# A change to a kernel

A Trainium2 kernel in raw Bass. Each change is traced through the code before it is run; then its result is given, and at the end why.

## The inputs

From the reference program:

~~~python
D_MODEL = 1024
BATCH = 1
SEQ = 512
DEPTH = 1
CHUNK = 64
N_MEM = 256
HEAD_DIM = 64
FOX_HEADS = 8
CHUNK_HEADS = 8
FOX_WIDTH = FOX_HEADS * HEAD_DIM
CHUNK_WIDTH = CHUNK_HEADS * HEAD_DIM
IN_COLS = 3 * FOX_WIDTH + FOX_HEADS + 3 * CHUNK_WIDTH
Q_BLOCK = 128
LEFT_CHUNKS = 8
REL_CLIP = 128
NUM_REL = CHUNK + REL_CLIP
MEM_HEADS = 4
MEM_HEAD_DIM = D_MODEL // MEM_HEADS
D_FF = -(-8 * D_MODEL // 768) * 256
EPS = 1e-6
NEG_INF = -1e30
N_MIXERS = 3
ATTN_GROUPS = ((128, 1), (512, 4), (2048, 16))
ATTN_N_GROUPS = len(ATTN_GROUPS)
ATTN_HEADS_PER_GROUP = 8
ATTN_HEAD_DIM = 64
ATTN_BLOCK = 128
ATTN_GROUP_WIDTH = ATTN_HEADS_PER_GROUP * ATTN_HEAD_DIM
ATTN_IN_WIDTH = ATTN_N_GROUPS * 3 * ATTN_GROUP_WIDTH
CONV_CHANNELS = D_MODEL
CONV_WIDTH = 31
HGRN_EXPAND = 128
HGRN_HEADS = D_MODEL // HGRN_EXPAND
HGRN_KEY_DIM = HGRN_HEADS * HGRN_EXPAND
HGRN_HEAD_V = D_MODEL // HGRN_HEADS
HGRN_VALUE_DIM = HGRN_HEADS * HGRN_HEAD_V
HGRN_CHUNK = 64
FFN_HIDDEN = 2816
def setup_inputs(seed=0):
    out = dict(first_inputs(seed))
    for name, value in second_inputs(seed + 1).items():
        if name != "x":
            out[name + "_2"] = value
    return out
def setup_inputs(seed=0):
    import zlib
    import numpy as np
    out = dict(_drawn_inputs(seed))
    spreads = {}
    factors = {'mixer_norm_2': 8.0,
     'ffn_norm_2': 6.859,
     'attn_q_gain_2': 8.0,
     'attn_k_gain_2': 8.0,
     'ffn_conv_b_2': 7.098}
    for name, (base, spread) in spreads.items():
        noise = np.random.default_rng([zlib.crc32(name.encode()), seed]).standard_normal(out[name].shape)
        drawn = base * np.exp(spread * noise) if base else spread * noise
        out[name] = __import__('jax').numpy.asarray(drawn.astype(out[name].dtype))
    for name, factor in factors.items():
        out[name] = (out[name] * factor).astype(out[name].dtype)
    return out
~~~

## The kernel

This version passes the check below. Parts that the changes do not touch are left out, as marked.

~~~python
import concourse.bass as bass
from concourse import mybir
from contextlib import ExitStack
S = 512
D = 1024
KT = D // 128
N_MEM = 256
HEADS = 8
HW = 512
N_REL = 192
D_FF = 2816
FT = D_FF // 128
IN_COLS = 3080
EPS = 1e-6
NEG = -1e30
CHUNK = 2048
CREDIT = 4
# ... lines 18 to 47 left out
        self.before = i * (per * gemm.signals) + (gemm.signal0 + o * gemm.signals)
# ... lines 49 to 51 left out
        self.last = self.last_of_gemm and gemm.name == GEMMS[-1][0]
def over_chunks(eng, gemm, body):
# ... lines 54 to 56 left out
    turns = gemm.chunks // 2 - odd
# ... lines 58 to 64 left out
def two_blocks_kernel(nc, A, out):
    F, R = mybir.dt.float32, mybir.dt.float32r
    ALU, ACT, AX = mybir.AluOpType, mybir.ActivationFunctionType, mybir.AxisListType
    ds = bass.ds
# ... lines 69 to 91 left out
    with ctx:
        def sb(name, shape, dt=F):
            return ctx.enter_context(nc.sbuf_tensor(name, shape, dt))
        def sem(name):
            return ctx.enter_context(nc.semaphore(name))
        raw = sb("raw", [128, 2, CHUNK])
        w_hi = sb("w_hi", [128, 2, CHUNK], R)
        w_lo = sb("w_lo", [128, 2, CHUNK], R)
        a_hi = sb("a_hi", [128, KT, S], R)
        a_lo = sb("a_lo", [128, KT, S], R)
        x_t = sb("x_t", [128, KT, S])
# ... lines 103 to 111 stand in the diff
        rstd = sb("rstd", [128, S])
        vec = sb("vec", [128, 3 * 128])
        gate_bias = sb("gate_bias", [8, 1])
        eps = sb("eps", [128, 1])
        row_sq = sb("row_sq", [128, 8])
        row_std = sb("row_std", [128, 8])
        row_rstd = sb("row_rstd", [128, 8])
        neg_max = sb("neg_max", [128, 4])
        row_sum = sb("row_sum", [128, 4])
        row_recip = sb("row_recip", [128, 4])
        mod4 = sb("mod4", [128, 4])
        ps = ctx.enter_context(nc.psum_tensor("ps", [128, 8, 512], F))
        rel_dram = nc.dram_tensor("rel_dram", [HEADS, 640], F, kind="Internal").ap()
        def region(start, *shape):
            n = 1
            for d in shape:
                n *= d
            ap = arena[:, start:start + n]
            if len(shape) == 2:
                ap = ap.rearrange("p (a b) -> p a b", b=shape[1])
            return ap
        def flat(start, n):
            return arena[:, ds(start, n)]
        def pair_of_hidden(c):
            return flat(c * (2 * S), 2 * S).rearrange("p (a n) -> p a n", a=2)
        QK_1, V_1, REL, HEADS_1, Y_1, MEM_K, MEM_V, MEM_Q, V_2 = (
            0, 8192, 12288, 16384, 0, 8192, 10240, 0, 12288)
        qk_1 = region(0, 16, S)
# ... lines 140 to 145 stand in the diff
        y_1 = region(0, KT, S)
        mem_tok = region(4096, 2, D)
        mem_t = region(6144, KT, N_MEM)
        mem_k = region(8192, KT, N_MEM)
        mem_v = region(10240, 2, D)
        mem_q = region(0, KT, S)
        mem_q_pad = region(12288, 4, S)
        hidden = region(0, FT, S)
        y_ffn = region(12288, KT, S)
        gate_act = region(16384, 2, S)
        conv = region(17408, 4, S)
        qk_2 = region(0, 24, S)
        v_2 = region(12288, 12, HW)
# ... lines 159 to 170 stand in the diff
        x_flat = x_t[:, :, :].rearrange("p k n -> p (k n)")
        raw_loaded = [sem("raw_loaded_0"), sem("raw_loaded_1")]
        weights_hi = sem("weights_hi")
        weights_split = sem("weights_split")
        tile_done = sem("tile_done")
        freed = {"act": sem("freed_by_act"), "dve": sem("freed_by_dve")}
        x_loaded, mem_loaded, vec_loaded = sem("x_loaded"), sem("mem_loaded"), sem("vec_loaded")
        rel_loaded, rel_stored, rel_spread = sem("rel_loaded"), sem("rel_stored"), sem("rel_spread")
        out_stored = [sem("out_stored_0"), sem("out_stored_1")]
        const_step, const_ready, mask_step, mask_ready = (
# ... lines 181 to 187 stand in the diff
        q_padded = sem("q_padded")
        pad_cleared = sem("pad_cleared")
        row_step, heads_scaled = sem("row_step"), sem("heads_scaled")
        silu_done = sem("silu_done")
        hidden_written, hidden_hi, hidden_split = sem("hidden_written"), sem("hidden_hi"), sem("hidden_split")
        conv_base, conv_tap = sem("conv_base"), sem("conv_tap")
        dil_sq, dil_mean, dil_std, dil_rstd, dil_written = (
            sem(n) for n in ("dil_sq", "dil_mean", "dil_std", "dil_rstd", "dil_written"))
        x_block2, x_final = sem("x_block2"), sem("x_final")
        freed_down = sem("freed_down")
        out_turned, out_copied = sem("out_turned"), sem("out_copied")
        class Norm:
            def __init__(self, n):
                self.sq, self.mean, self.std, self.rstd, self.value, self.hi, self.ready = (
                    sem(f"{n}_{s}") for s in ("sq", "mean", "std", "rstd", "value", "hi", "ready"))
        norms = {n: Norm(n) for n in ("mix_pre", "mix_post", "mem_kv_pre", "mem_pre", "mem_post",
                                      "ffn_pre", "ffn_post", "mixer_2", "ffn_2")}
        class Turn:
            def __init__(self, n):
                self.turned, self.hi, self.read = sem(f"{n}_turned"), sem(f"{n}_hi"), sem(f"{n}_read")
        turns = {n: Turn(n) for n in ("x", "mem", "mix", "memo", "dil")}
# ... lines 209 to 213 left out
        class Units:
# ... lines 215 to 218 left out
            def last(self, p):
                return isinstance(p, int) and p == self.pairs - 1
            def padded(self, p, half):
                return p * (2 * self.pads) + (self.pads0 + (half + 1) * self.pads)
            def keys(self, u):
                return (u % 4 + 1) * 128
            def scores(self, u):
                return ps[:, 4 + u % 2, 0:self.keys(u)]
            def turned(self, u):
# ... lines 228 to 247 left out
        class Heads64(Units):
            def __init__(self, base, pads0, pads, q, v, out):
                super().__init__(base, pads0, pads, 4, 64)
                self.q, self.v, self.to = q, v, out
            def pad(self, dve, p, half):
                rows = slice(64 * half, 64 * half + 64)
# ... lines 254 to 270 stand in the diff
                return flat(p * 128 + (HEADS_1 + u % 4 * D + self.to + u // 4 * 64), 64)
        class MemoryHeads(Units):
            def keys(self, u):
                return N_MEM
            def pad(self, dve, p, half):
                dve.tensor_scalar(mem_q_pad[:, 2 * half:2 * half + 2, :],
                                  flat(p * (4 * S) + (MEM_Q + half * 2 * S), 2 * S).rearrange("p (a n) -> p a n", a=2),
                                  0.0625, None, ALU.mult).then_inc(q_padded, 1)
            def score(self, pe, p, u):
                half, i = u // 4, u % 4
                for k in range(2):
                    last = pe.matmul(self.scores(u), mem_q_pad[:, 2 * half + k, i * 128:(i + 1) * 128],
# ... lines 283 to 289 left out
        class DilatedHeads(Units):
            def keys(self, u):
                return 768
            def scores(self, u):
                b = 4 * (1 - u % 2)
                return ps[:, b:b + 2, :].rearrange("p b n -> p (b n)")[:, 0:768]
            def turned(self, u):
# ... lines 297 to 299 left out
            def pad(self, dve, p, half):
                rows = slice(64 * half, 64 * half + 64)
                for g in range(3):
                    dve.tensor_scalar(q_pad_2[rows, 3 * half + g, :], arena[rows, ds(p * S + 8 * g * S, S)], 0.125, None,
                                      ALU.mult).then_inc(q_padded, 1)
# ... lines 305 to 317 stand in the diff
            def out(self, p, u):
                return flat(p * S + (u % 4 * 128 + u // 4 * 64), 64)
        FOX = Heads64(CREDIT, 0, 2, 0, 0, 0)
        CHUNKED = Heads64(CREDIT + 32, 16, 1, 8, 4, HW)
        MEMORY = MemoryHeads(CREDIT + 64, 24, 1, 2, 256)
        DILATED = DilatedHeads(CREDIT + 80, 28, 3, 4, 64)
        block = ctx.enter_context(nc.Block())
        @block.sync
        def _(sp):
            def load_chunk(ch):
                sp.wait_ge(weights_split, ch.g + (CREDIT - 1))
# ... lines 329 to 340 left out
            for b in range(4):
                sp.dma_start(x_tok[:, b, :], A["x"][0, b * 128:(b + 1) * 128, :]).then_inc(x_loaded, 16)
            for name, *_ in GEMMS:
                over_chunks(sp, G[name], load_chunk)
            for b in range(4):
                sp.wait_ge(out_copied, b + 1)
                sp.dma_start(out[0, b * 128:(b + 1) * 128, :], out_tok[:, b % 2, :]).then_inc(out_stored[b % 2], 16)
            for b in range(2):
                sp.wait_ge(out_stored[b], 32)
# ... lines 350 to 383 stand in the diff
            def load_vectors():
                def rows(name, v):
                    n, at = v.shape[0] // 128, VEC[name]
                    act.dma_start(vec_rows[at % 128:at % 128 + n, at // 128, :],
                                  v.rearrange("(a n) -> a n", n=128)).then_inc(vec_loaded, 16)
                act.wait_ge(vec_cleared, 1)
                for name, key in (("mix_pre", "g_mix_pre"), ("mix_post", "g_mix_post"), ("mem_pre", "g_mem_pre"),
# ... lines 391 to 393 left out
                    rows(name, A[key][0])
                for tap in range(3):
                    rows(f"tap{tap}", A["ffn_conv_w_2"][0, tap])
                for name, key in (("q_gain", "attn_q_gain_2"), ("k_gain", "attn_k_gain_2")):
                    for half in range(2):
# ... lines 399 to 407 stand in the diff
                act.wait_ge(raw_loaded[ch.next_slot], ch.next_loads)
                if not ch.first:
                    act.wait_ge(tile_done, ch.before)
                act.activation(w_hi[:, ch.next_slot, :], raw[:, ch.next_slot, :], ACT.Copy).then_inc(weights_hi, 1)
# ... lines 412 to 418 left out
            def std_of(norm, tokens=S):
                act.wait_ge(norm.mean, KT)
                act.activation(std[:, 0:tokens], ps[:, 4, 0:tokens], ACT.Sqrt, bias=eps[:, :]).then_inc(norm.std, 1)
            def operand_hi(norm, tokens=S):
                for k in range(KT):
                    act.wait_ge(norm.value, k + 1)
                    act.activation(a_hi[:, k, 0:tokens], normed[:, k % 2, 0:tokens], ACT.Copy).then_inc(norm.hi, 1)
            def turned_hi(turn, tiles, gain, columns):
                for f in range(tiles):
                    act.wait_ge(turn.turned, f + 1)
                    act.activation(columns(a_hi, f), ps[:, 4 + f % 4, :].rearrange("p (r j) -> p r j", r=4),
                                   ACT.Identity, scale=1.0 if gain is None else gain(f)).then_inc(turn.hi, 1)
# ... lines 431 to 437 left out
            def feature_tiles(dst, first=0, tokens=S):
                return lambda ch, j, src: act.activation(
                    arena[:, ds(ch.c * (2 * tokens) + (dst + (first + j) * tokens), tokens)], src[:, 0:tokens], ACT.Copy)
            def token_tiles(dst, first):
                return lambda ch, j, src: act.activation(
                    dst[:, first + 2 * j:first + 2 * j + 2, ds(ch.c * 256, 256)],
                    src.rearrange("p (b n) -> p b n", b=2), ACT.Copy)
# ... lines 445 to 450 stand in the diff
                               accum_out=row_sum[:, u % 4:u % 4 + 1]).then_inc(probs_done, 1)
            def attention(units):
                units.pipeline(act, lead=lambda p, u: exps(units, p, u))
            act.sem_inc(freed["act"], CREDIT)
            act.sem_inc(probs_done, CREDIT)
            load_vectors()
            squares_of(norms["mix_pre"], x_t, ready=(turns["x"].read, 1))
            std_of(norms["mix_pre"])
            act.wait_ge(raw_loaded[0], 32)
            act.activation(w_hi[:, 0, :], raw[:, 0, :], ACT.Copy).then_inc(weights_hi, 1)
            operand_hi(norms["mix_pre"])
            z, e, u_ = probs[0:8, 0, 0:S], probs[0:8, 1, 0:S], probs_t[0:8, 0, 0:S]
# ... lines 463 to 468 stand in the diff
            act.wait_ge(gate_step, 1)
# ... lines 470 to 475 stand in the diff
            tiles_out("chunk_v", token_tiles(v_1, 4))
            attention(FOX)
            attention(CHUNKED)
            squares_of(norms["mem_kv_pre"], mem_t, N_MEM, ready=(turns["mem"].read, 1))
            std_of(norms["mem_kv_pre"], N_MEM)
            act.wait_ge(heads_done, CREDIT + 64)
            for b in range(4):
                for half in range(2):
# ... lines 484 to 486 left out
                    act.activation(squares[:, n % 2, :], heads_1[:, b, half * HW:(half + 1) * HW], ACT.Square,
                                   accum_out=row_sq[:, n:n + 1]).then_inc(row_step, 1)
            act.wait_ge(row_step, 8)
            act.activation(row_std[:, :], row_sq[:, :], ACT.Sqrt, scale=1.0 / HW, bias=eps[:, :]).then_inc(row_step, 1)
# ... lines 491 to 493 left out
            for k in range(KT):
                act.wait_ge(norms["mem_kv_pre"].value, k + 1)
                act.activation(a_hi[:, k, 0:N_MEM], mem_t[:, k, :], ACT.Copy).then_inc(norms["mem_kv_pre"].hi, 1)
# ... lines 497 to 513 left out
            def gate(ch):
                split_hi(ch)
                act.wait_ge(tile_done, ch.before + 1)
                act.wait_ge(hidden_written, ch.c + (CREDIT - 1))
                act.activation(gate_act[:, ch.o, :], ps[:, 2 * ch.o, :], ACT.Silu).then_inc(silu_done, 1)
            def rows_hi(ch):
                if not ch.last:
                    split_hi(ch)
                if not ch.last_of_gemm:
                    to = 2 * ((ch.o + 1) % 2)
                    act.activation(a_hi[:, to:to + 2, :], pair_of_hidden(ch.c + 1), ACT.Copy).then_inc(hidden_hi, 1)
            def first_rows_hi(gemm, written):
# ... lines 526 to 534 stand in the diff
            squares_of(norms["ffn_post"], y_ffn, ready=(freed_down, 1))
            std_of(norms["ffn_post"])
            squares_of(norms["mixer_2"], x_t, ready=(norms["ffn_post"].ready, 1))
            std_of(norms["mixer_2"])
            operand_hi(norms["mixer_2"])
            with act.Fori(0, 3) as grp:
                for c in range(6):
                    ch = Chunk(G["dil_in"], grp, 6, c)
                    split_hi(ch)
                    if c < 4:
                        for j in range(2):
                            t, n = 2 * c + j, 8 * grp + (2 * c + j)
                            act.wait_ge(tile_done, ch.before + (j + 1))
                            act.wait_ge(dil_mean, n - 1 + CREDIT)
                            act.activation(squares[:, t % 2, :], ps[:, t % 4, :], ACT.Square).then_inc(dil_sq, 1)
                            act.wait_ge(dil_mean, n + 1 + CREDIT)
                            act.wait_ge(dil_rstd, n + CREDIT)
                            act.activation(std[:, :], ps[:, 4 + t % 2, :], ACT.Sqrt, bias=eps[:, :]).then_inc(dil_std, 1)
# ... lines 553 to 561 left out
            def conv_gate(ch):
                split_hi(ch)
                for j in range(2):
                    act.wait_ge(tile_done, ch.before + (j + 1))
                    act.wait_ge(hidden_written, ch.c + (2 * CREDIT + FT - 1))
                    act.activation(conv[:, 2 * ch.o + j, :], ps[:, (ch.o * 2 + j) % 4, :], ACT.Identity,
                                   bias=vcol("conv_b", ch.c + j * FT), scale=vcol("tap2", ch.c + j * FT))\
# ... lines 569 to 575 left out
        def _(dve):
# ... lines 577 to 584 left out
            def operand(name, src, used, permute=False):
# ... lines 586 to 598 left out
                for k in range(KT):
# ... lines 600 to 602 left out
                    dve.tensor_tensor(a_lo[:, k, :], normed[:, k % 2, :], a_hi[:, k, :].bitcast(F),
                                      ALU.subtract).then_inc(norm.ready, 1)
            def residual(name, y):
                norm = norms[name]
                def value(k):
                    dve.scalar_tensor_tensor(out=y[:, k, :], in0=y[:, k, :], scalar=vcol(name, k), in1=rstd[:, :],
                                             op0=ALU.mult, op1=ALU.mult).then_inc(norm.value, 1)
                value(0)
                for k in range(KT):
# ... lines 612 to 614 left out
                    dve.tensor_tensor(x_t[:, k, :], x_t[:, k, :], y[:, k, :], ALU.add).then_inc(norm.ready, 1)
            def turned_lo(turn, tiles, gain, columns):
                for f in range(tiles):
# ... lines 618 to 620 left out
                    if gain is None:
                        dve.tensor_tensor(columns(a_lo, f), src, hi, ALU.subtract).then_inc(turn.read, 1)
                    else:
                        dve.scalar_tensor_tensor(out=columns(a_lo, f), in0=src, scalar=gain(f), in1=hi,
                                                 op0=ALU.mult, op1=ALU.subtract).then_inc(turn.read, 1)
            def splits(name):
                over_chunks(dve, G[name], split_lo)
            def pad(units, p, half):
                units.pad(dve, p, half)
            def lead(units):
                def f(p, u):
# ... lines 632 to 637 stand in the diff
                        pad(units, p + 1, u // 4)
                return f
            def turned_out(units):
                def f(p, u):
                    n = units.number(p, u)
                    dve.wait_ge(turned, n + 1)
                    dve.wait_ge(values_done, n - 1)
                    dve.tensor_copy(probs_t[:, u % 2, 0:units.keys(u)], units.turned(u)).then_inc(turned_read, 1)
                return f
            def heads_out(units):
                def f(p, u):
                    n = units.number(p, u)
                    dve.wait_ge(probs_done, n + 1)
                    dve.reciprocal(row_recip[:, u % 4:u % 4 + 1], row_sum[:, u % 4:u % 4 + 1]).then_inc(recip_done, 1)
                    dve.wait_ge(recip_done, n + 1)
                    dve.wait_ge(values_done, n + 1)
                    dve.tensor_scalar(units.out(p, u), ps[:, 2 + u % 2, 0:units.width], row_recip[:, u % 4:u % 4 + 1],
                                      None, ALU.mult).then_inc(heads_done, 1)
# ... lines 656 to 661 left out
            dve.memset(eps[:, :], EPS).then_inc(const_ready, 1)
# ... lines 663 to 670 left out
            for s in (max_done, turned_read, recip_done, heads_done):
                dve.sem_inc(s, CREDIT)
            for f in range(KT):
                dve.wait_ge(turns["x"].turned, f + 1)
                dve.tensor_copy(x_t[:, f, :], ps[:, 4 + f % 4, :]).then_inc(turns["x"].read, 1)
# ... lines 676 to 686 left out
            dve.wait_ge(gate_step, 2)
            dve.tensor_scalar(u_, e, 1.0, None, ALU.add).then_inc(gate_step, 1)
            dve.wait_ge(gate_step, 4)
            dve.tensor_scalar(r, u_, -1.0, None, ALU.add).then_inc(gate_step, 1)
            dve.wait_ge(gate_step, 5)
            dve.tensor_tensor(r, e, r, ALU.subtract).then_inc(gate_step, 1)
            dve.reciprocal(w, u_).then_inc(gate_step, 1)
            dve.wait_ge(gate_step, 7)
            dve.tensor_tensor(r, r, w, ALU.mult).then_inc(gate_step, 1)
            dve.wait_ge(gate_step, 8)
            dve.tensor_tensor(r, r, ln, ALU.add).then_inc(gate_step, 1)
            dve.wait_ge(gate_step, 9)
# ... lines 699 to 717 stand in the diff
                dve.wait_ge(turns["mem"].turned, f + 1)
                dve.tensor_copy(mem_t[:, f, :], ps[:, 4 + f % 4, 0:N_MEM]).then_inc(turns["mem"].read, 1)
            rstd_of(norms["mem_kv_pre"], N_MEM)
            for k in range(KT):
                dve.scalar_tensor_tensor(out=mem_t[:, k, :], in0=mem_t[:, k, :], scalar=vcol("mem_kv_pre", k),
                                         in1=rstd[:, 0:N_MEM], op0=ALU.mult, op1=ALU.mult)\
# ... lines 724 to 727 left out
            for b in range(4):
                for half in range(2):
                    n = 2 * b + half
                    part = heads_1[:, b, half * HW:(half + 1) * HW]
                    dve.tensor_scalar(part, part, row_rstd[:, n:n + 1], None, ALU.mult).then_inc(heads_scaled, 1)
# ... lines 733 to 736 left out
            for k in range(KT):
                dve.wait_ge(norms["mem_kv_pre"].hi, k + 1)
                dve.tensor_tensor(a_lo[:, k, 0:N_MEM], mem_t[:, k, :], a_hi[:, k, 0:N_MEM].bitcast(F),
                                  ALU.subtract).then_inc(norms["mem_kv_pre"].ready, 1)
            rstd_of(norms["mix_post"])
# ... lines 742 to 747 stand in the diff
            dve.wait_ge(freed["act"], CREDIT + G["mem_q"].freed_end)
            attention(MEMORY)
            turned_lo(turns["memo"], KT, None, straight)
            splits("mem_o")
            rstd_of(norms["mem_post"])
# ... lines 753 to 755 left out
            def gated(ch):
# ... lines 757 to 759 left out
                dve.tensor_tensor(arena[:, ds(ch.c * S, S)], gate_act[:, ch.o, :],
                                  ps[:, 2 * ch.o + 1, :], ALU.mult).then_inc(hidden_written, 1)
                dve.wait_ge(hidden_written, ch.c + (CREDIT + 1))
                dve.sem_inc(freed["dve"], 2)
            def rows_lo(ch, base):
                if not ch.last:
                    split_lo(ch)
                if not ch.last_of_gemm:
                    to = 2 * ((ch.o + 1) % 2)
                    dve.wait_ge(hidden_hi, ch.c + (base + 2))
                    dve.tensor_tensor(a_lo[:, to:to + 2, :], pair_of_hidden(ch.c + 1),
                                      a_hi[:, to:to + 2, :].bitcast(F), ALU.subtract).then_inc(hidden_split, 1)
            def first_rows_lo(base):
                dve.wait_ge(hidden_hi, base + 1)
                dve.tensor_tensor(a_lo[:, 0:2, :], hidden[:, 0:2, :], a_hi[:, 0:2, :].bitcast(F),
                                  ALU.subtract).then_inc(hidden_split, 1)
            over_chunks(dve, G["ffn_up"], gated)
            first_rows_lo(0)
# ... lines 778 to 792 stand in the diff
                for c in range(6):
                    ch = Chunk(G["dil_in"], grp, 6, c)
                    split_lo(ch)
                    for j in range(2):
                        if c < 4:
                            t, n = 2 * c + j, 8 * grp + (2 * c + j)
                            dve.wait_ge(dil_std, n + 1)
                            dve.wait_ge(freed["dve"], ch.freed + (j + CREDIT))
                            dve.reciprocal(rstd[:, :], std[:, :]).then_inc(dil_rstd, 1)
                            dve.wait_ge(dil_rstd, n + 1 + CREDIT)
                            dve.scalar_tensor_tensor(
                                out=arena[:, ds(n * S, S)], in0=ps[:, t % 4, :],
                                scalar=vcol("q_gain" if c < 2 else "k_gain", grp), in1=rstd[:, :],
                                op0=ALU.mult, op1=ALU.mult).then_inc(freed["dve"], 1)
# ... lines 807 to 812 left out
            dve.wait_ge(freed["dve"], CREDIT + G["dil_in"].freed_end)
# ... lines 814 to 860 left out
        def _(pe):
# ... lines 862 to 873 left out
            def feature_major(name, previous, tokens=S, tiles=2, k_tiles=KT):
                enter(name, previous)
                by = G[name].freed_by
                def body(ch):
                    chunk_ready(ch)
                    whi, wlo = weights(ch.slot, k_tiles)
                    for j in range(tiles):
# ... lines 881 to 883 left out
                        for k in range(k_tiles):
                            last = three(ps[:, bank, 0:tokens], (whi[:, k, cols], wlo[:, k, cols]),
# ... lines 886 to 888 left out
            def token_chunk(ch, by, bank0, blocks):
                chunk_ready(ch)
                whi, wlo = weights(ch.slot, KT)
                for j in range(2):
                    pe.wait_ge(freed[by], ch.freed + (j + 1))
                    for h in range(blocks):
                        b = blocks * j + h
                        tok = slice(b * 128, b * 128 + 128)
                        for k in range(KT):
                            last = three(ps[:, (bank0 + j) % 4, h * 256:h * 256 + 256],
# ... lines 899 to 904 left out
            def down(name, previous, base):
                enter(name, previous)
                def body(ch):
# ... lines 908 to 910 left out
                    for k in range(2):
                        for j in range(8):
                            cols = slice(j * 128, j * 128 + 128)
                            at = 2 * (ch.o % 2) + k
                            last = three(ps[:, j, :], (whi[:, k, cols], wlo[:, k, cols]),
# ... lines 916 to 924 left out
            def turn(t, tiles, src, blocks=4):
                for f in range(tiles):
                    if f >= 4:
                        pe.wait_ge(t.read, f - 3)
                    for b in range(blocks):
                        last = pe.transpose(ps[:, 4 + f % 4, b * 128:(b + 1) * 128], src(f, b), ident[:, :])
# ... lines 931 to 939 left out
            def turn_probs(units):
                def f(p, u):
# ... lines 942 to 944 left out
                    for b in range(units.keys(u) // 128):
                        last = pe.transpose(units.turned(u)[:, b * 128:(b + 1) * 128],
# ... lines 947 to 949 left out
            def values(units):
                def f(p, u):
# ... lines 952 to 955 left out
                    for b in range(blocks):
                        last = pe.matmul(ps[:, 2 + u % 2, 0:units.width], probs_t[:, u % 2, b * 128:(b + 1) * 128],
# ... lines 958 to 962 left out
            for s in (scores_done, turned, values_done, dil_mean):
                pe.sem_inc(s, CREDIT)
            pe.wait_ge(const_ready, 6)
            for f in range(KT):
                if f >= 4:
                    pe.wait_ge(turns["x"].read, f - 3)
                for b in range(4):
                    if f == 0:
                        pe.wait_ge(x_loaded, 64)
                    last = pe.transpose(ps[:, 4 + f % 4, b * 128:(b + 1) * 128], x_tok[:, b, f * 128:(f + 1) * 128],
                                        ident[:, :])
                last.then_inc(turns["x"].turned, 1)
            pe.wait_ge(vec_loaded, 20 * 16)
            for t in range(3):
                pe.transpose(ps[:, 0, t * 128:(t + 1) * 128], vec_rows[:, t, :], ident[:, :]).then_inc(vec_turned, 1)
            pe.wait_ge(turns["x"].read, KT)
# ... lines 979 to 984 left out
            for k in range(KT):
                last = three(ps[:, 0, :], (whi[:, k, 0:128], wlo[:, k, 0:128]), (a_hi[:, k, :], a_lo[:, k, :]),
                             k == 0, k == KT - 1)
            last.then_inc(tile_done, 1)
            feature_major("fox_qk", "forget")
            token_major("fox_v", "fox_qk")
# ... lines 991 to 999 stand in the diff
            pe.wait_ge(turns["mem"].read, KT)
            means(norms["mem_kv_pre"], N_MEM)
            pe.wait_ge(norms["mem_kv_pre"].std, 1)
            pe.wait_ge(heads_scaled, 8)
            turn(turns["mix"], KT, lambda f, b: heads_1[:, b, f * 128:(f + 1) * 128])
            pe.wait_ge(turns["mix"].read, KT)
# ... lines 1006 to 1016 left out
            pe.wait_ge(heads_done, CREDIT + 80)
            turn(turns["memo"], KT, lambda f, b: heads_1[:, b, f * 128:(f + 1) * 128])
            pe.wait_ge(turns["memo"].read, KT)
# ... lines 1020 to 1035 left out
            with pe.Fori(0, 3) as grp:
                for c in range(6):
# ... lines 1038 to 1043 left out
                    for j in range(2):
# ... lines 1045 to 1047 left out
                        for k in range(KT):
                            last = three(ps[:, t % 4, :], (whi[:, k, cols], wlo[:, k, cols]),
                                         (a_hi[:, k, :], a_lo[:, k, :]), k == 0, k == KT - 1)
                        last.then_inc(tile_done, 1)
                        if t >= 1:
                            head_mean(8 * grp + (t - 1), t - 1)
# ... lines 1054 to 1060 stand in the diff
            pe.wait_ge(turns["dil"].read, 4)
            feature_major("dil_out", "dil_in", tiles=4, k_tiles=4)
            means(norms["ffn_2"])
            pe.wait_ge(norms["ffn_2"].ready, KT)
            feature_major("conv_up", "dil_out")
            down("conv_down", "conv_up", 11)
            for b in range(4):
# ... lines 1068 to 1071 left out
                for f in range(KT):
                    last = pe.transpose(ps[:, 2 * (b % 2) + f // 4, (f % 4) * 128:(f % 4 + 1) * 128],
                                        x_t[:, f, b * 128:(b + 1) * 128], ident[:, :])
                last.then_inc(out_turned, 1)
# ... lines 1076 to 1094 left out
~~~

## The check

Each version is built for the chip and then run in the instruction-level simulator with its race detector on. The run must end, and the outputs must be finite and agree with the reference within bounds. A version can fail by a data race, a semaphore race, a deadlock, NaN or inf, wrong values, a read of memory that it has not written, or a refusal by the build. The simulator fills memory that was never written with NaN and refuses most reads of bytes that still belong to an earlier tile. The race detector takes semaphore waits and drains, with what follows from them, as order. Queue order serves between TensorE's matmuls and transposes, except in the row-tile case below; on another engine it does not order a compute instruction's write after an earlier compute instruction's read, whatever the distance. It also counts as data races, when nothing orders them, two engines on one PSUM bank and 32-partition quadrant, reads included; two matmuls from different row tiles of one tiling mode into one bank and quadrant; and two Pool instructions in which different Q7 cores both read or both write the same 16 partitions, the cores being counted from each operand's start partition. A wait on an engine's compute instruction covers its earlier compute instructions. Most reads of SBUF or PSUM bytes last written under another tensor's name are refused, padding included.

## Change 1, to the kernel above

~~~diff
--- before.py
+++ after.py
@@ -103,9 +103,10 @@
         arena = sb("arena", [128, 21504])
         probs = sb("probs", [128, 2, 768])
         probs_t = sb("probs_t", [128, 2, 768])
-        consts = sb("consts", [128, 1920])
+        masks = sb("masks", [128, 1152], R)
         ident = sb("ident", [128, 128])
-        flip = sb("flip", [128, 128])
+        ident_r = sb("ident_r", [128, 128], R)
+        sel_col = sb("sel_col", [128, HEADS])
         mean_d = sb("mean_d", [128, 128])
         mean_head = sb("mean_head", [128, 128])
         std = sb("std", [128, S])
@@ -140,6 +141,9 @@
         v_1 = region(8192, 8, HW)
         rel = region(12288, HEADS, S)
         rel_rows = arena[0:HEADS, 12288:12288 + 640]
+        rel_back = region(16384, HEADS, S)
+        rel_pad = region(0, 2, S)
+        causal_made = region(20864, 128)
         heads_1 = region(16384, 4, D)
         q_pad_1 = region(20480, 2, S)
         x_tok = region(16384, 4, D)
@@ -159,12 +163,14 @@
         q_pad_2 = region(18432, 6, S)
         heads_2 = region(0, 4, S)
         out_tok = region(12288, 2, D)
-        causal = consts[:, 0:128]
-        minus_sel = consts[:, 128:1152].rearrange("p (h n) -> p h n", h=HEADS)
-        decay = consts[:, 1152:1664]
-        sel_pad = consts[:, 1664:1920].rearrange("p (a n) -> p a n", a=2)
-        band = consts[:, 0:896]
-        stride_masks = consts[:, 896:1152]
+        decay = masks[:, 0:512]
+        causal = masks[:, 512:640]
+        sel_pad = masks[:, 640:896].rearrange("p (a n) -> p a n", a=2)
+        decay_made = probs[0:8, 0, 0:S]
+        band = masks[:, 0:896]
+        stride_masks = masks[:, 896:1152]
+        masks_made = region(14336, 1152)
+        band_made, stride_made = masks_made[:, 0:896], masks_made[:, 896:1152]
         squares = probs[:, :, 0:S]
         normed = probs_t[:, :, 0:S]
         vec_rows = region(20480, 3, 128)
@@ -181,7 +187,7 @@
             sem("const_step"), sem("const_ready"), sem("mask_step"), sem("mask_ready"))
         vec_cleared, vec_turned, vec_ready = sem("vec_cleared"), sem("vec_turned"), sem("vec_ready")
         gate_step, decay_ready = sem("gate_step"), sem("decay_ready")
-        rel_row, rel_ready = sem("rel_row"), sem("rel_ready")
+        rel_row, rel_ready, rel_padded = sem("rel_row"), sem("rel_ready"), sem("rel_padded")
         scores_done, max_done, probs_done, turned, turned_read, values_done, recip_done, heads_done = (
             sem(n) for n in ("scores_done", "max_done", "probs_done", "turned", "turned_read",
                              "values_done", "recip_done", "heads_done"))
@@ -254,17 +260,18 @@
                 dve.tensor_scalar(q_pad_1[rows, half, :], arena[rows, ds(p * S + (QK_1 + self.q * S), S)], 0.125, None,
                                   ALU.mult).then_inc(q_padded, 1)
                 if self.pads == 2:
-                    dve.tensor_copy(sel_pad[:, half, :], consts[:, ds(p * 256 + (128 + half * 128), 128)])\
+                    dve.tensor_copy(sel_pad[:, half, :], sel_col[:, ds(p * 2 + half, 1)].to_broadcast([128, 128]))\
                        .then_inc(q_padded, 1)
             def score(self, pe, p, u):
                 half, i, n = u // 4, u % 4, self.keys(u)
-                pe.matmul(self.scores(u), q_pad_1[:, half, i * 128:(i + 1) * 128],
-                          flat(p * S + (QK_1 + (self.q + 4) * S), n), start=True, stop=False)
-                if self.pads == 2:
-                    pe.matmul(self.scores(u), sel_pad[:, half, :], decay[:, 0:n], start=False, stop=False)
-                    return pe.matmul(self.scores(u)[:, n - 128:n], ident[:, :], causal, start=False, stop=True)
-                return pe.matmul(self.scores(u), flip[:, :], flat(p * (2 * S) + (REL + half * S + (3 - i) * 128), n),
-                                 start=False, stop=True)
+                last = pe.matmul(self.scores(u), q_pad_1[:, half, i * 128:(i + 1) * 128],
+                          flat(p * S + (QK_1 + (self.q + 4) * S), n), start=True, stop=self.pads == 1)
+                if self.pads == 1:
+                    return last
+                pe.matmul(self.scores(u), sel_pad[:, half, :], decay[:, 0:n], start=False, stop=False)
+                return pe.matmul(self.scores(u)[:, n - 128:n], ident_r[:, :], causal, start=False, stop=True)
+            def bias(self, u):
+                return rel_pad[:, u // 4, (3 - u % 4) * 128:S]
             def value(self, p, u, b):
                 return flat(p * 128 + (V_1 + (self.v + b) * HW + u // 4 * 64), 64)
             def out(self, p, u):
@@ -305,13 +312,13 @@
             def score(self, pe, p, u):
                 half, r = u // 4, u % 4
                 out, own = self.scores(u), slice(r * 128, (r + 1) * 128)
-                pe.matmul(out[:, S:768], ident[:, :], stride_masks, start=True, stop=False)
+                pe.matmul(out[:, S:768], ident_r[:, :], stride_masks, start=True, stop=False)
                 for g in (1, 2):
                     at = S + (g - 1) * 128
                     pe.matmul(out[:, at:at + 128], q_pad_2[:, 3 * half + g, own],
                               flat(p * S + ((8 * g + 4) * S + r * 128), 128), start=False, stop=g == 2)
                 pe.matmul(out[:, 0:S], q_pad_2[:, 3 * half, own], flat(p * S + 4 * S, S), start=True, stop=False)
-                return pe.matmul(out[:, 0:S], ident[:, :], band[:, (3 - r) * 128:(7 - r) * 128], start=False, stop=True)
+                return pe.matmul(out[:, 0:S], ident_r[:, :], band[:, (3 - r) * 128:(7 - r) * 128], start=False, stop=True)
             def value(self, p, u, b):
                 tile = b if b < 4 else 4 * (b - 3) + u % 4
                 return flat(p * 128 + (V_2 + tile * HW + u // 4 * 64), 64)
@@ -350,34 +357,48 @@
         @block.gpsimd
         def _(pool):
             pool.memset(ident[:, :], 0.0).then_inc(const_step, 1)
-            pool.memset(causal, 0.0).then_inc(const_step, 1)
-            pool.memset(minus_sel, 0.0).then_inc(const_step, 1)
+            pool.memset(causal_made, 0.0).then_inc(const_step, 1)
+            pool.memset(sel_col[:, :], 0.0).then_inc(const_step, 1)
             pool.memset(mean_d[:, :], 1.0 / D).then_inc(const_ready, 1)
-            pool.memset(flip[:, :], 0.0).then_inc(const_step, 1)
-            pool.wait_ge(const_step, 4)
-            pool.affine_select(out=flip[:, :], in_=flip[:, :], compare_op=ALU.not_equal, fill=1.0,
-                               base=-127, pattern=[[1, 128]], channel_multiplier=1).then_inc(const_ready, 1)
+            pool.memset(decay.bitcast(F), 0.0).then_inc(const_ready, 1)
+            pool.wait_ge(const_step, 3)
             pool.affine_select(out=ident[:, :], in_=ident[:, :], compare_op=ALU.not_equal, fill=1.0,
                                base=0, pattern=[[-1, 128]], channel_multiplier=1).then_inc(const_ready, 1)
-            pool.affine_select(out=causal, in_=causal, compare_op=ALU.is_ge, fill=NEG,
+            pool.affine_select(out=causal_made, in_=causal_made, compare_op=ALU.is_ge, fill=NEG,
                                base=0, pattern=[[-1, 128]], channel_multiplier=1).then_inc(const_ready, 1)
-            pool.affine_select(out=minus_sel, in_=minus_sel, compare_op=ALU.not_equal, fill=-1.0,
-                               base=0, pattern=[[-1, HEADS], [0, 128]], channel_multiplier=1).then_inc(const_ready, 1)
+            pool.affine_select(out=sel_col[:, :], in_=sel_col[:, :], compare_op=ALU.not_equal, fill=-1.0,
+                               base=0, pattern=[[-1, HEADS]], channel_multiplier=1).then_inc(const_step, 1)
+            pool.wait_ge(const_step, 4)
+            pool.affine_select(out=sel_col[:, :], in_=sel_col[:, :], compare_op=ALU.not_equal, fill=-1.0,
+                               base=-32, pattern=[[-1, HEADS]], channel_multiplier=1).then_inc(const_ready, 1)
             pool.wait_ge(rel_row, 2)
             pool.dma_start(rel_dram, rel_rows).then_inc(rel_stored, 16)
             pool.wait_ge(rel_stored, 16)
-            pool.dma_start(rel, bass.AP(rel_dram.tensor, 0, [[1, 128], [640, HEADS], [1, S]])).then_inc(rel_spread, 16)
+            pool.wait_ge(turns["x"].read, KT)
+            pool.dma_start(rel_back, bass.AP(rel_dram.tensor, 0, [[1, 128], [640, HEADS], [1, S]]))\
+                .then_inc(rel_spread, 16)
+            pool.wait_ge(rel_spread, 16)
+            pool.tensor_copy(rel, rel_back[:, :, ::-1]).then_inc(rel_row, 1)
+            pool.wait_ge(rel_row, 3)
+            pool.memset(rel[0:64, :, S - 64:S], NEG).then_inc(rel_ready, 1)
+            pool.wait_ge(rel_ready, 1)
+            pool.wait_ge(scores_done, CREDIT + 32)
+            with pool.Fori(0, HEADS // 2) as p:
+                for half in range(2):
+                    pool.wait_ge(max_done, p * 8 + (CHUNKED.base + 4 * half - 4))
+                    pool.tensor_copy(rel_pad[:, half, :], flat(p * (2 * S) + (REL + half * S), S))\
+                        .then_inc(rel_padded, 1)
             pool.wait_ge(scores_done, CREDIT + 64)
             pool.dma_start(mem_tok, A["mem"][0].rearrange("(b p) n -> p b n", p=128)).then_inc(mem_loaded, 16)
-            pool.memset(band, 0.0).then_inc(mask_step, 1)
-            pool.memset(stride_masks, 0.0).then_inc(mask_step, 1)
+            pool.wait_ge(max_done, CREDIT + 64)
+            pool.memset(masks_made, 0.0).then_inc(mask_step, 1)
+            pool.wait_ge(mask_step, 1)
+            pool.affine_select(out=band_made, in_=band_made, compare_op=ALU.is_ge, fill=NEG, base=3,
+                               pattern=[[-1, 7], [-4, 128]], channel_multiplier=4).then_inc(mask_step, 1)
             pool.wait_ge(mask_step, 2)
-            pool.affine_select(out=band, in_=band, compare_op=ALU.is_ge, fill=NEG, base=3,
-                               pattern=[[-1, 7], [-4, 128]], channel_multiplier=4).then_inc(mask_step, 1)
-            pool.wait_ge(mask_step, 3)
-            pool.affine_select(out=band, in_=band, compare_op=ALU.is_ge, fill=NEG, base=125,
+            pool.affine_select(out=band_made, in_=band_made, compare_op=ALU.is_ge, fill=NEG, base=125,
                                pattern=[[1, 7], [4, 128]], channel_multiplier=-4).then_inc(mask_ready, 1)
-            pool.affine_select(out=stride_masks, in_=stride_masks, compare_op=ALU.is_ge, fill=NEG, base=0,
+            pool.affine_select(out=stride_made, in_=stride_made, compare_op=ALU.is_ge, fill=NEG, base=0,
                                pattern=[[0, 2], [-1, 128]], channel_multiplier=1).then_inc(mask_ready, 1)
         @block.scalar
         def _(act):
@@ -399,9 +420,7 @@
                         at = VEC[name]
                         act.dma_start(vec_rows[at % 128:at % 128 + 3, at // 128, half * 64:half * 64 + 64],
                                       A[key][0]).then_inc(vec_loaded, 16)
-                act.dma_start(rel_rows[:, 383:575], bass.AP(A["rel_bias"].tensor, N_REL - 1, [[N_REL, HEADS], [-1, N_REL]]),
-                              allow_slow_non_contiguous=True)\
-                   .then_inc(rel_loaded, 16)
+                act.dma_start(rel_rows[:, 64:256], A["rel_bias"][0]).then_inc(rel_loaded, 16)
                 act.dma_start(gate_bias[:, :], A["b_fgate"][0].rearrange("(h a) -> h a", a=1),
                               allow_slow_non_contiguous=True).then_inc(vec_loaded, 16)
             def split_hi(ch):
@@ -445,6 +464,12 @@
             def exps(units, p, u):
                 n, U = units.number(p, u), units.keys(u)
                 act.wait_ge(max_done, n + 1)
+                if units is CHUNKED:
+                    act.wait_ge(recip_done, n - 3)
+                    act.activation(probs[:, u % 2, 0:U], probs[:, u % 2, 0:U], ACT.Exp, scale=-1.0,
+                                   bias=neg_max[:, u % 4:u % 4 + 1],
+                                   accum_out=row_sum[:, u % 4:u % 4 + 1]).then_inc(probs_done, 1)
+                    return
                 act.wait_ge(turned, n - 1)
                 act.wait_ge(recip_done, n - 3)
                 act.activation(probs[:, u % 2, 0:U], units.scores(u), ACT.Exp, bias=neg_max[:, u % 4:u % 4 + 1],
@@ -463,6 +488,9 @@
             first = Chunk(G["forget"], 0, 2, 0)
             split_hi(first)
             act.wait_ge(tile_done, 1)
+            act.wait_ge(const_ready, 6)
+            act.activation(ident_r[:, :], ident[:, :], ACT.Copy).then_inc(decay_ready, 1)
+            act.activation(causal, causal_made, ACT.Copy).then_inc(decay_ready, 1)
             act.activation(z, ps[0:8, 0, :], ACT.Identity, bias=gate_bias[:, :]).then_inc(freed["act"], 1)
             act.wait_ge(freed["act"], CREDIT + 1)
             act.activation(e, z, ACT.Abs).then_inc(gate_step, 1)
@@ -470,6 +498,8 @@
             act.activation(e, e, ACT.Exp, scale=-1.0).then_inc(gate_step, 1)
             act.wait_ge(gate_step, 3)
             act.activation(probs_t[0:8, 1, 0:S], u_, ACT.Ln).then_inc(gate_step, 1)
+            act.wait_ge(gate_step, 12)
+            act.activation(decay[0:8, :], decay_made, ACT.Copy).then_inc(decay_ready, 1)
             tiles_out("fox_qk", feature_tiles(QK_1))
             tiles_out("fox_v", token_tiles(v_1, 0))
             tiles_out("chunk_qk", feature_tiles(QK_1, 8))
@@ -526,9 +556,12 @@
                 act.wait_ge(hidden_written, written)
                 act.wait_ge(tile_done, gemm.signal0)
                 act.activation(a_hi[:, 0:2, :], hidden[:, 0:2, :], ACT.Copy).then_inc(hidden_hi, 1)
+            act.wait_ge(mask_ready, 8)
+            act.activation(masks[:, :], masks_made, ACT.Copy).then_inc(mask_ready, 1)
             over_chunks(act, G["ffn_up"], gate)
             first_rows_hi(G["ffn_down"], CREDIT + FT)
             over_chunks(act, G["ffn_down"], rows_hi)
+            act.wait_ge(mask_ready, 9)
             act.wait_ge(tile_done, G["ffn_down"].signal_end)
             for k in range(KT):
                 act.activation(y_ffn[:, k, :], ps[:, k, :], ACT.Copy).then_inc(freed_down, 1)
@@ -632,6 +665,18 @@
                     n = units.number(p, u)
                     dve.wait_ge(scores_done, n + 1)
                     dve.wait_ge(probs_done, n - 3)
+                    if units is CHUNKED:
+                        dve.wait_ge(turned, n - 1)
+                        if u % 4 == 0:
+                            dve.wait_ge(rel_padded, p * 2 + (u // 4 + 1))
+                        dve.wait_ge(rel_ready, 1)
+                        dve.tensor_tensor_reduce(out=probs[:, u % 2, 0:units.keys(u)], in0=units.scores(u),
+                                                 in1=units.bias(u), scale=-1.0, scalar=3e38, op0=ALU.add,
+                                                 op1=ALU.min, accum_out=neg_max[:, u % 4:u % 4 + 1])\
+                           .then_inc(max_done, 1)
+                        if u in (3, 7) and not units.last(p):
+                            pad(units, p + 1, u // 4)
+                        return
                     dve.tensor_reduce(neg_max[:, u % 4:u % 4 + 1], units.scores(u), axis=AX.X, op=ALU.max,
                                       negate=True).then_inc(max_done, 1)
                     if u in (3, 7) and not units.last(p):
@@ -699,19 +744,20 @@
             dve.scalar_tensor_tensor(out=r, in0=z, scalar=0.0, in1=r, op0=ALU.min, op1=ALU.subtract)\
                .then_inc(gate_step, 1)
             dve.memset(w, 1.0).then_inc(gate_step, 1)
-            dve.memset(decay, 0.0).then_inc(gate_step, 1)
-            dve.wait_ge(gate_step, 12)
-            dve.tensor_tensor_scan(decay[0:8, :], w, r, 0.0, ALU.mult, ALU.add).then_inc(decay_ready, 1)
+            dve.wait_ge(gate_step, 11)
+            dve.tensor_tensor_scan(decay_made, w, r, 0.0, ALU.mult, ALU.add).then_inc(gate_step, 1)
+            dve.wait_ge(decay_ready, 3)
+            dve.tensor_tensor(decay[32:40, :], decay_made, decay[0:8, :].bitcast(F), ALU.subtract)\
+               .then_inc(decay_ready, 1)
             dve.wait_ge(rel_loaded, 16)
-            dve.tensor_copy(rel_rows[:, 0:383], rel_rows[:, 383:384].to_broadcast([HEADS, 383])).then_inc(rel_row, 1)
-            dve.tensor_copy(rel_rows[:, 575:640], rel_rows[:, 574:575].to_broadcast([HEADS, 65])).then_inc(rel_row, 1)
+            dve.tensor_copy(rel_rows[:, 0:64], rel_rows[:, 64:65].to_broadcast([HEADS, 64])).then_inc(rel_row, 1)
+            dve.tensor_copy(rel_rows[:, 256:640], rel_rows[:, 255:256].to_broadcast([HEADS, 384])).then_inc(rel_row, 1)
             for name in ("fox_qk", "fox_v", "chunk_qk", "chunk_v"):
                 splits(name)
-            dve.wait_ge(rel_spread, 16)
-            dve.memset(rel[64:128, :, S - 64:S], NEG).then_inc(rel_ready, 1)
             dve.memset(q_pad_1, 0.0).then_inc(pad_cleared, 1)
             dve.wait_ge(pad_cleared, 4)
             dve.wait_ge(freed["act"], CREDIT + G["chunk_v"].freed_end)
+            dve.wait_ge(rel_ready, 1)
             attention(FOX)
             attention(CHUNKED)
             for f in range(KT):
@@ -742,6 +788,15 @@
             residual("mix_post", y_1)
             splits("mem_k")
             splits("mem_v")
+            dve.wait_ge(mask_ready, 2)
+            dve.tensor_reduce(mod4[:, :], ident[:, :].rearrange("p (a b) -> p b a", b=4), axis=AX.X, op=ALU.add)\
+               .then_inc(mask_ready, 1)
+            dve.wait_ge(mask_ready, 3)
+            dve.tensor_scalar(mod4[:, :], mod4[:, :], -1.0, -NEG, ALU.add, ALU.mult).then_inc(mask_ready, 1)
+            dve.wait_ge(mask_ready, 4)
+            for b in range(4):
+                part = stride_made[:, 128:256].rearrange("p (a b) -> p b a", b=4)[:, b, :]
+                dve.tensor_scalar(part, part, mod4[:, b:b + 1], None, ALU.add).then_inc(mask_ready, 1)
             rstd_of(norms["mem_pre"])
             operand("mem_pre", x_t, G["mem_v"].signal_end)
             splits("mem_q")
@@ -778,15 +833,6 @@
             over_chunks(dve, G["ffn_down"], lambda ch: rows_lo(ch, 0))
             rstd_of(norms["ffn_post"])
             residual("ffn_post", y_ffn)
-            dve.wait_ge(mask_ready, 2)
-            dve.tensor_reduce(mod4[:, :], ident[:, :].rearrange("p (a b) -> p b a", b=4), axis=AX.X, op=ALU.add)\
-               .then_inc(mask_ready, 1)
-            dve.wait_ge(mask_ready, 3)
-            dve.tensor_scalar(mod4[:, :], mod4[:, :], -1.0, -NEG, ALU.add, ALU.mult).then_inc(mask_ready, 1)
-            dve.wait_ge(mask_ready, 4)
-            for b in range(4):
-                part = stride_masks[:, 128:256].rearrange("p (a b) -> p b a", b=4)[:, b, :]
-                dve.tensor_scalar(part, part, mod4[:, b:b + 1], None, ALU.add).then_inc(mask_ready, 1)
             rstd_of(norms["mixer_2"])
             operand("mixer_2", x_t, G["ffn_down"].signal_end, permute=True)
             with dve.Fori(0, 3) as grp:
@@ -991,9 +1037,8 @@
             feature_major("chunk_qk", "fox_v")
             token_major("chunk_v", "chunk_qk")
             enter("", "chunk_v")
-            pe.wait_ge(decay_ready, 1)
+            pe.wait_ge(decay_ready, 4)
             attention(FOX)
-            pe.wait_ge(rel_ready, 1)
             attention(CHUNKED)
             pe.wait_ge(mem_loaded, 16)
             turn(turns["mem"], KT, lambda f, b: mem_tok[:, b, f * 128:(f + 1) * 128], 2)
@@ -1054,7 +1099,7 @@
                     if c == 3:
                         head_mean(8 * grp + 7, 7)
             enter("", "dil_in")
-            pe.wait_ge(mask_ready, 8)
+            pe.wait_ge(mask_ready, 9)
             attention(DILATED)
             pe.wait_ge(heads_done, CREDIT + 112)
             turn(turns["dil"], 4, lambda f, b: heads_2[:, f, b * 128:(b + 1) * 128])
~~~

### Trace

1. Hunks in order.
   - Buffers: `consts` (1920) and `flip` (128) go. `masks` (1152, R), `ident_r` (128, R) and `sel_col` (8) come.
   - Arena views: `rel_back` 16384..20480, `rel_pad` 0..1024, `causal_made` 20864..20992, `masks_made` 14336..15488. `decay_made` is `probs[0:8, 0, 0:S]`.
   - Semaphore `rel_padded`.
   - Heads64: `sel_pad` from `sel_col`; the bias matmul is dropped for CHUNKED; new `bias(u)`.
   - DilatedHeads: `ident_r` with R masks.
   - Pool: constants, reversal of `rel`, `rel_pad` loop, masks in the arena.
   - ACT: contiguous `rel_bias` load, CHUNKED exps in place, copies into `ident_r`, `causal`, `decay`, `masks`.
   - DVE: `tensor_tensor_reduce` in `lead`, scan into `decay_made`, low part at rows 32:40, new row fills, `mod4` block moved earlier.
   - PE: `decay_ready` 4, no `rel_ready` wait, `mask_ready` 9.

2. Space. 1920+128 = 2048 words become 1152+128+8 = 1288, a shrink.

3. Constants on Pool. `const_step` gets 3 from the memsets; `wait_ge(const_step, 3)` covers them. The first `sel_col` select makes 4, and `wait_ge(const_step, 4)` orders the second, in-place one. `const_ready`: `mean_d`, `decay`, `ident`, `causal_made`, `sel_col` give 5, plus `eps` on DVE 6, the same total as before (`flip` and `minus_sel` replaced). Lines 663 to 670 are left out. `sel_col[p, h]` is -1 where p = h and where p = 32+h, otherwise 0.

4. Does `causal_made` collide? `vec_rows` is 20480..20864 and ends where it starts. `q_pad_1` (20480..21504) covers it, and DVE clears that. ACT reads `causal_made` with `decay_ready` 2; DVE passes `dve.wait_ge(decay_ready, 3)` before the memset of `q_pad_1`. Closed.

5. Gate chain. `gate_step`: Abs 1, Exp 2, `u_` 3, Ln 4, then 5, 6, 7, 8, 9, the min/subtract 10, `w` memset 11. `wait_ge(gate_step, 11)` precedes the scan, which makes 12, and ACT waits 12. The scan writes over `z`, since `z = probs[0:8, 0, 0:S]`. The last reader of `z` is step 10, covered. `w` is live while `z` is, so they are distinct. ACT then writes `decay[0:8]` (3), and DVE writes the difference at 32:40 (4). The two inputs both start at partition 0, the output at 32, a quadrant start. Each increment comes after the previous is waited for or is made by a later compute instruction of the same engine, so nothing races on the semaphore.

6. Values of FOX. `sel_pad` rows h and 32+h are -1; `decay` holds the rounded part at h and the rest at 32+h. The sum is -(hi+lo), the old `-decay`. Other rows are zero on both sides; Pool's memset covers all 128 rows and ACT waited `const_ready` 6 before writing. The first read of `masks` on PE follows `decay_ready` 4, which also covers `ident_r` and `causal`. The zeros are written as `decay.bitcast(F)` and read as R; zero is the same in both. Whether the builder objects to such a producer, the Trainium skill does not say.

7. Table of relative biases. Old: the row at 383+j held bias[191-j], and the flipped read gave index 127-m+s', so bias index 191-(127-m+s'-383) = 447+m-s'. New: row x holds bias[x-64], `rel[m, h, s'] = row[m+511-s']`, so the bias index is 447+m-s'. Equal. Below 64 it is bias[0], above 255 bias[191], and the largest x is 638 < 640. Old NEG rows 64:128, flipped, are rows 0:64; new memset is `rel[0:64, :, S - 64:S]`. Same mask.

8. Ordering there. `rel_back` overwrites `x_tok`: `pool.wait_ge(turns["x"].read, KT)` follows all PE transposes of it. `rel` overwrites `rel_rows` (12288..12928): `rel_stored` 16 means the store has finished reading. `rel_spread` 16 precedes the copy, `rel_row` 3 precedes the memset. Input and output start at partition 0, so each Q7 core stays on its 16 partitions. `heads_1` shares 16384..20480 with `rel_back`, and DVE waits `rel_ready` 1 before FOX. Closed. The view `rel_back[:, :, ::-1]` is a step of -1 in the last dim within its own row.

9. `rel_pad` at 0..1024 is FOX q tiles 0 and 1. `scores_done` CREDIT+32 = 36 implies all FOX scores and hence all their DVE pads. FOX k starts at tile 4. CHUNKED q starts at tile 8, `mem_tok` at 4096. Closed.

10. Pool loop, with `CHUNKED.base` 36. p=0: waits 32 and 36, `rel_padded` 1 and 2. p=1 half 0: wait 8+32 = 40, which is unit 39 (p=0, u=3) done, the last reader of half 0. Half 1: 44, u=7 done. p=3: 56 and 60. DVE at p=1, u=0 waits 3, at p=3, u=4 waits 8. Could they block each other? DVE at p=1, u=0 needs count 3, which needs `max_done` 40, already given. No cycle. Width: `(3-u%4)*128:S` is (u%4+1)*128, equal to `keys`.

11. DVE now writes `probs[:, u%2]`. Readers of the slot: PE transposes of unit n-2; `dve.wait_ge(turned, n - 1)` covers them and, behind them, the ACT exp. ACT reads after `max_done` n+1. Does the earlier wait make a cycle? Unit n-2's transpose needs its probs, which need `max_done` n-1, given by an earlier lead. The pipeline's skew is left out, but with leads one step ahead of `turned_out`, all earlier needs precede. `neg_max` reuse is held by `probs_done` n-3, `row_sum` by `recip_done` n-3. The scores bank is released by ACT's `probs_done`, which now follows DVE's read, so PE still waits long enough.

12. Values: out = -(score+bias), minimum from 3e38 is -max; exp(-out + neg_max) = exp(score+bias-max). One PSUM input, one SBUF input on VectorE: legal, since the Trainium skill's PSUM page allows at most one tensor input from PSUM. Both start at partition 0.

13. `masks_made` 14336..15488. `mem_q_pad` ends at 14336, `hidden` at 11264, `gate_act` begins at 16384. It lies over `rel`, last read by Pool's own copy for p=3. Queue order would not serve there, but `pool.wait_ge(max_done, CREDIT + 64)` means DVE's last unit, which had waited `rel_padded` 8. Closed. `y_ffn` covers it later; `act.wait_ge(mask_ready, 9)` stands between ACT's read and those writes. The destination of `mem_o` is in left-out lines.

14. Mask counts. `mask_step` 1, 2; `mask_ready` Pool 2, DVE 3, 4, then four adds to 8, ACT 9, PE waits 9. The stride select follows the memset through `mask_step` 1. The copy writes over `decay`, `causal` and `sel_pad`, whose PE reads ended before the memory blocks. All 1152 columns are initialised. The removed PE wait on `rel_ready` went with the matmul that read `rel`.

15. R operands: `ident_r` with `causal` (128 columns), `stride_masks` (256), `band` (512): both sides R, each inside one bank. Rounding -1e30 leaves exp at 0.

16. Weighing. No fault is found in the printed lines. The riskiest new access is DVE writing `probs` in `lead`, closed by `dve.wait_ge(turned, n - 1)`; next is the reuse of `rel_pad`, closed by the `max_done` wait. What remains is builder acceptance of the F-written zeros read as R and of the reversed slice. The forecast is a pass.

Verdict before the run: it passes the check (chance of passing: 75 in 100).

### Result

The version passed the check.

## Why change 1 passed

A near version failed with a data race:

~~~text
RaceCondition: Single-core race (core 0)
WRITE(arena) without proper synchronization with prior op READ(arena) which is Pool instruction #17, but this WRITE is only synchronized with Pool instructions through #14.
Prior Instruction I-609 :  PL TensorCopy wait:S[rel_spread]>=16 out=[dt.float32@arena_set+12288:[[21504, 128], [1, 4096]]] in=[dt.float32@arena_set+16895:[[21504, 128], [512, 8], [-1, 512]]]  update:S[rel_row]++1
[cut]
~~~

From that version to this one:

~~~diff
--- before.py
+++ after.py
@@ -670,4 +670,5 @@
                         if u % 4 == 0:
                             dve.wait_ge(rel_padded, p * 2 + (u // 4 + 1))
+                        dve.wait_ge(rel_ready, 1)
                         dve.tensor_tensor_reduce(out=probs[:, u % 2, 0:units.keys(u)], in0=units.scores(u),
                                                  in1=units.bias(u), scale=-1.0, scalar=3e38, op0=ALU.add,
@@ -757,4 +758,5 @@
             dve.wait_ge(pad_cleared, 4)
             dve.wait_ge(freed["act"], CREDIT + G["chunk_v"].freed_end)
+            dve.wait_ge(rel_ready, 1)
             attention(FOX)
             attention(CHUNKED)
~~~

The tightest spot is the new staging view `rel_back = region(16384, HEADS, S)`. It lies over `heads_1 = region(16384, 4, D)`, which DVE fills in FOX through `heads_out`. Pool's `pool.tensor_copy(rel, rel_back[:, :, ::-1])` must finish reading before the first of those writes. Before the change `rel` was loaded straight into its place at 12288 and only the input tile `x_tok` had used this region; DVE waited on `rel_spread` before its own memset of `rel`.

The passing version puts `dve.wait_ge(rel_ready, 1)` before `attention(FOX)`. `rel_ready` is raised by Pool's memset, which itself follows `pool.wait_ge(rel_row, 3)`, the copy's own increment. So the wait covers the copy.

The near version lacks that line. Its message names the prior read: a Pool TensorCopy from `arena_set+16895` with steps 512 and -1, which spans 16384 to 20479. The write is ordered only through Pool instruction #14, while the copy is #17. The message does not name the writer; it is likely a FOX `heads_out` write, since no printed DVE or PE wait on Pool after the copy stands before it. The other added wait, inside the CHUNKED branch, comes after FOX and could not order that write.

The deciding rule comes from the check and the message: a write after another engine's read needs a semaphore wait that reaches that read.

The trace in hindsight. Step 8 decided it: it placed `rel_back` over `heads_1` and closed the overlap with DVE's wait on `rel_ready` 1 before FOX, after `rel_row` 3 on Pool. That is the wait the near version lacks. Step 16 ranked the `probs` write and `rel_pad` as riskier and left this one out of its ranking.

Recounted: 2048 against 1288 words, bias index 447+m-s', waits 40, 44, 56 and 60, `rel_padded` 8, `mask_ready` 9.

Step 11 rests on the left-out pipeline and PE score lines, step 5 on the left-out definitions of `r` and `w`, and step 13 leaves the `mem_o` destination open. The result settles the doubts about F-written zeros read as R and about the reversed slice, for the build and simulator only; a chip was not run.

To carry over. When a change stages data in an arena region that a later phase on another engine overwrites, find the last read of the staged data and check that the overwriting engine waits, before its first write there, on a semaphore raised by that read, by a later compute instruction of the reading engine after a compute read, or behind a wait for either or, after a compute read, behind an explicit drain of the reading engine.
